# A change to a kernel

A Trainium2 kernel in Tile. Each change is traced through the code before it is run; then its result is given, and at the end why.

## The inputs

From the reference program:

~~~python
D_MODEL = 1024
BATCH = 1
SEQ = 256
DEPTH = 1
CHUNK = 64
EPS = 1e-6
D_MIX = D_MODEL
D_A = D_MIX // 2
A_HEADS = 4
A_HEAD_DIM = D_A // A_HEADS
GMLP_BLOCK = 128
D_B = D_MIX - D_A
B_HEADS = 4
B_KEY_DIM = D_B // B_HEADS
B_VAL_DIM = D_B // B_HEADS
D_BK = B_HEADS * B_KEY_DIM
D_BV = B_HEADS * B_VAL_DIM
D_IN = 2 * D_A + 2 * D_BK + 2 * D_BV
N_GROUPS = 4
EXPERTS_PER_GROUP = 8
N_EXPERTS = N_GROUPS * EXPERTS_PER_GROUP
TOP_K_IN_GROUP = 2
D_EXPERT = D_MODEL // 2
MOE_BLOCK = 256
DEPTH_2 = 2
N_MIXERS = 2
N_NSA_LAYERS = (DEPTH_2 + 1) // 2
N_DIFF_LAYERS = DEPTH_2 // 2
HEAD_DIM = 64
ROPE_DIM = HEAD_DIM // 4
ROPE_THETA = 500000.0
NSA_HEADS = D_MODEL // HEAD_DIM
NSA_GROUPS = 4
NSA_HPG = NSA_HEADS // NSA_GROUPS
CMP_BLOCK = 32
CMP_STRIDE = 16
CMP_HIDDEN = 2 * HEAD_DIM
SEL_BLOCK = 64
SEL_TOPK = 16
WINDOW = 512
NSA_Q_CHUNK = 64
NSA_Q_W = NSA_HEADS * HEAD_DIM
NSA_KV_W = NSA_GROUPS * HEAD_DIM
NSA_IN = NSA_Q_W + 6 * NSA_KV_W + 3 * NSA_HEADS
ATT_BLOCK = 128
def setup_inputs(seed=0):
    out = dict(first_inputs(seed))
    for name, value in second_inputs(seed + 1).items():
        if name != "x":
            out[name + "_2"] = value
    return out
def setup_inputs(seed=0):
    import zlib
    import numpy as np
    out = dict(_drawn_inputs(seed))
    spreads = {}
    factors = {'gmlp_v_gain': 2.845,
     'hgrn_lower_bounds': 5.428,
     'b_group_router': 8.0,
     'b_expert_router': 4.302,
     'ln_mix_g_2': 8.0,
     'ln_mlp_g_2': 2.899,
     'b_ada_2': 2.717,
     'nsa_b_gate_2': 8.0,
     'nsa_q_gain_2': 8.0,
     'nsa_k_gain_2': 8.0,
     'nsa_pe_k_2': 8.0,
     'nsa_pe_v_2': 3.435,
     'diff_q_gain_2': 8.0,
     'diff_k_gain_2': 8.0,
     'diff_lk1_2': 3.779,
     'diff_lq2_2': 8.0,
     'diff_lk2_2': 8.0,
     'diff_subln_g_2': 171.012}
    for name, (base, spread) in spreads.items():
        noise = np.random.default_rng([zlib.crc32(name.encode()), seed]).standard_normal(out[name].shape)
        drawn = base * np.exp(spread * noise) if base else spread * noise
        out[name] = __import__('jax').numpy.asarray(drawn.astype(out[name].dtype))
    for name, factor in factors.items():
        out[name] = (out[name] * factor).astype(out[name].dtype)
    return out
~~~

## The kernel

This version passes the check below. Parts that the changes do not touch are left out, as marked.

~~~python
import itertools
import math
from contextlib import ExitStack
import numpy as np
import concourse.bass as bass
import concourse.tile as tile
from concourse import mybir
from concourse.bass import ds
from concourse.masks import make_identity
from concourse._compat import with_exitstack
F32 = mybir.dt.float32
F32R = mybir.dt.float32r
# ... lines 13 to 19 left out
AX = mybir.AxisListType
PSUM = bass.MemoryType.PSUM
P = 128
T = 256
D = 1024
KD = D // P
# ... lines 26 to 32 left out
def block_kernel(ctx: ExitStack, tc: tile.TileContext, A: dict, out: bass.AP):
    nc = tc.nc
    const = ctx.enter_context(tc.tile_pool(name="const", bufs=1, reuse_waits="tile"))
    ring = ctx.enter_context(tc.tile_pool(name="ring", bufs=RING))
    acc_pool = ctx.enter_context(tc.tile_pool(name="acc", bufs=4, space=PSUM))
    mm_pool = ctx.enter_context(tc.tile_pool(name="mm", bufs=4, space=PSUM))
    split = ctx.enter_context(tc.tile_pool(name="split", bufs=3, reuse_waits="tile"))
    small = ctx.enter_context(tc.tile_pool(name="small", bufs=2, reuse_waits="tile"))
    scratch = ctx.enter_context(tc.tile_pool(name="scratch", bufs=4, reuse_waits="tile"))
    def mm(shape=(P, 512), name="mm"):
        return mm_pool.tile(list(shape), F32, tag="mm", name=name)
    def acc(shape=(P, 512), name="acc"):
        return acc_pool.tile(list(shape), F32, tag="acc", name=name)
    def sc(shape=(P, 512), name="sc"):
        return scratch.tile(list(shape), F32, tag="sc", name=name)
# ... lines 48 to 50 left out
    ident = const.tile([P, P], F32, name="ident")
# ... lines 52 to 58 left out
    def vec_group(items):
# ... lines 60 to 72 left out
        vcols.append(const.tile([P, P], F32, name=f"cols{g}"))
        vused.append(n)
    def vec_columns(g):
        ps = mm(name="vcps")
# ... lines 77 to 103 left out
    def halves(t):
        c = t.shape[2]
        n = max(1, 1024 // c)
        got = []
        for k0 in range(0, t.shape[1], n):
            v = t[:, k0 : min(k0 + n, t.shape[1]), :]
            w = v.shape[1] * c
            hi = split.tile([P, 1024], F32R, tag="whi", name="whi")[:, :w].rearrange("p (k c) -> p k c", c=c)
            lo = split.tile([P, 1024], F32R, tag="wlo", name="wlo")[:, :w].rearrange("p (k c) -> p k c", c=c)
# ... lines 113 to 119 left out
    ada_at = [0, 0, 0.0]
# ... lines 121 to 129 left out
    def ada_tiles(behind=None):
        ada_close()
        v, q, _ = ada_at
# ... lines 133 to 135 left out
        ps = mm(name="adaps")[:, :T]
# ... lines 137 to 153 left out
        nc.vector.tensor_tensor(ada_acc, ada_acc, ps, op=ALU.add)
# ... lines 155 to 171 left out
    def ada_half(behind=None):
        for _ in ada_tiles(behind):
            pass
# ... lines 175 to 179 left out
    def ada_vector(acc):
        ada_close()
        v, q, _ = ada_at
# ... lines 183 to 186 left out
        for kk in range(2):
# ... lines 188 to 192 left out
        ada_at[1] = q + 1
# ... lines 194 to 261 left out
    def norm_chunk(k, r, gain, bias=None):
# ... lines 263 to 273 left out
    def normed(r, gain, bias=None):
        for k in range(KD):
            norm_chunk(k, r, gain, bias)
    def transposed(src, sink, pairs=range(KD // 2)):
        for kk in pairs:
            ps = mm((P, 2, T), name="tps")
            for j in range(2):
                k = 2 * kk + j
                for m in range(2):
                    nc.tensor.transpose(ps[:, j, m * P : (m + 1) * P], src[m][:, k * P : (k + 1) * P], ident)
            sink(kk, ps)
# ... lines 285 to 291 left out
    def proj_T_steps(w, c0, outs, n=512):
# ... lines 293 to 306 left out
    def proj_T(w, c0, outs, n=512):
        for _ in proj_T_steps(w, c0, outs, n):
            pass
    def proj_steps(w, c0, outs, n=512):
        for k0, t in colblock(w, c0, n):
            for k1, hi, lo in halves(t):
                for kk in range(hi.shape[1]):
                    k = k0 + k1 + kk
                    for m in range(2):
                        for i, (a, b) in enumerate(passes((hi, lo), (hT_hi, hT_lo))):
                            nc.tensor.matmul(
                                outs[m],
                                b[:, k, m * P : (m + 1) * P],
                                a[:, kk, :],
                                start=(k == 0 and i == 0),
                                stop=(k == KD - 1 and i == 2),
                            )
                    yield
    def proj(w, c0, outs, n=512):
        for _ in proj_steps(w, c0, outs, n):
            pass
    def rows(w, r0, outs, acts, a0, first, after=None):
# ... lines 329 to 351 left out
    def add_pair(pr, bank, gate=None):
# ... lines 353 to 362 left out
    def closing(banks, gate=None, st=None, each=None):
# ... lines 364 to 377 left out
    def steps(gen, n):
        for _ in range(n):
            if next(gen, 0) is None:
                chains.tick()
    def split_out(parts, kk, ps, scale=None):
        hi, lo = (t[:, kk : kk + ps.shape[1], :] for t in parts)
# ... lines 384 to 389 left out
    def out_early(w, r0, got, gate=None):
# ... lines 391 to 411 left out
    def out_late(w, r0, got, gate=None, st=None, each=None):
# ... lines 413 to 416 left out
    class Chains:
        def __init__(self):
            self.live = []
        def add(self, gen, wait=0):
            self.live.append([wait, gen])
        def tick(self, n=1):
            for c in list(self.live):
                c[0] -= n
                while c[0] <= 0:
                    got = next(c[1], None)
                    if got is None:
                        self.live.remove(c)
                        break
                    c[0] += got
# ... lines 431 to 433 left out
    chains = Chains()
    ready = set()
    def need(what):
        while what not in ready:
            assert chains.live
            chains.tick()
    def ticking(steps, n=1):
        for _ in steps:
            chains.tick(n)
    wr = const.tile([P, KD, 36], F32, name="wr")
    brt = const.tile([P, 36], F32, name="brt")
    with tc.tile_pool(name="pa", bufs=1, reuse_waits="tile") as pa:
        def pt(name, shape=(P, 4, T), tag=None, dt=F32):
# ... lines 447 to 543 left out
        def hgrn():
# ... lines 545 to 565 left out
            br = pt("br", (P, 16, 64), "f")
# ... lines 567 to 633 left out
            outs = []
# ... lines 635 to 695 left out
        ps = mm((P, 4, P), name="wsps")
# ... lines 697 to 723 left out
        for n, _ in enumerate(proj_steps(w_in, 0, ups)):
# ... lines 725 to 775 left out
    with (
        tc.tile_pool(name="more", bufs=MORE, reuse_waits="tile") as more,
        tc.tile_pool(name="pb", bufs=1, reuse_waits="tile") as pb,
        tc.tile_pool(name="pe", bufs=2, reuse_waits="tile") as pe,
    ):
        def bt(name, shape, dt=F32, tag=None):
# ... lines 782 to 843 left out
        def natural(h, behind=None):
            s = slice(h * 512, (h + 1) * 512)
            for m in range(2):
                ps = route[h][m]
                hi = y_hi[:, m, s]
# ... lines 849 to 853 left out
                else:
                    with tc.issue_after(behind.ins):
                        nc.vector.scalar_tensor_tensor(
                            y_lo[:, m, s], ps, r2[:, m : m + 1], hi.bitcast(F32), op0=ALU.mult, op1=ALU.subtract
                        )
        natural(0)
        for _ in range(2):
            ada_half([route["last"]])
# ... lines 862 to 869 left out
        nc.gpsimd.tensor_tensor(gex, lgg[:, :, 0:4], gtop[:, :, 0:1].to_broadcast([P, 2, 4]), op=ALU.subtract)
        nc.scalar.activation(gex, gex, AF.Exp)
        ex2 = bt("ex2", (P, 2, 1))
        nc.gpsimd.tensor_tensor(ex2, etop[:, :, 1:2], etop[:, :, 0:1], op=ALU.subtract)
        nc.scalar.activation(ex2, ex2, AF.Exp)
        def token_weights():
            gsum = bt("gsum", (P, 2, 1))
            with tc.issue_after(first_hot[0].ins):
                nc.vector.tensor_reduce(gsum, gex, axis=AX.X, op=ALU.add)
# ... lines 879 to 881 left out
            nc.vector.reciprocal(w1, den)
# ... lines 883 to 889 left out
            nc.vector.tensor_reduce(rmx, rank, axis=AX.XY, op=ALU.max)
            rps = mm(name="rps")
            nc.tensor.transpose(rps[0:1, 0:P], rmx, ident)
            rtop = bt("rtop", (1, 1))
            nc.vector.tensor_reduce(rtop, rps[0:1, 0:P], axis=AX.X, op=ALU.max)
# ... lines 895 to 898 left out
        tiles = {}
        rings = itertools.cycle([ring] * 2 + [more] * MORE + [ring] * (RING - 2))
        def load_expert(e, part):
            if part == "d" and e == NE - 1:
                v = wd_all[e].rearrange("(k p) c -> p k c", p=P)
                tiles[e, part] = [load(v[:, :, i : i + 512], 512, next(rings)) for i in (0, 512)]
            elif part == "d":
                v = wd_all[e].rearrange("(k p) c -> p k c", p=P)
                tiles[e, part] = [load(v[:, i : i + 2, :], D, next(rings)) for i in (0, 2)]
            else:
                v = (wg_all if part == "g" else wu_all)[e].rearrange("(k p) c -> p k c", p=P)
                tiles[e, part] = [load(v[:, i : i + 4, :], 512, next(rings)) for i in (0, 4)]
# ... lines 911 to 913 left out
        order.append((NE - 1, "d"))
# ... lines 915 to 917 left out
        def past_slots():
            rv = nc.values_load(rint[0:1, 0:1], min_val=0, max_val=T)
            with tc.If(rv > SLOTS):
                rb2 = mm(name="rbps")
                spread(r2, rb2[:, 0:T])
                n2T = [sc((P, 2, T), name="n2T") for _ in range(4)]
                for k in range(KD):
# ... lines 925 to 935 left out
                with tc.For_i(0, NE, 1) as ei:
                    wps = mm(name="owps")
                    for m in range(2):
                        nc.tensor.matmul(
                            wps[:, m * P : (m + 1) * P],
                            over[:, m, 0:1].to_broadcast([P, P]),
                            ident,
# ... lines 943 to 948 left out
                    for part in range(2):
                        wgt = [split.tile([P, 1024], F32R, tag="whi", name="og").bitcast(F32) for _ in range(2)]
                        wut = [split.tile([P, 1024], F32R, tag="wlo", name="ou").bitcast(F32) for _ in range(2)]
# ... lines 952 to 959 left out
                        for f in range(2):
                            gp = mm((P, 2, T), name="ogp")
                            for s, w in enumerate((wgt, wut)):
                                for k in range(KD):
                                    nc.tensor.matmul(
                                        gp[:, s, :],
# ... lines 966 to 968 left out
                                        stop=(k == KD - 1),
                                    )
                            o = oh[:, 2 * part + f, :]
                            nc.scalar.activation(o, gp[:, 0, :], AF.Silu)
                            nc.vector.tensor_tensor(o, o, gp[:, 1, :], op=ALU.mult)
                            nc.vector.tensor_tensor(o, o, wrow, op=ALU.mult)
                    for half in range(2):
                        wdt = []
                        for i in range(2):
# ... lines 978 to 985 left out
                            wdt.append(t)
# ... lines 987 to 1003 left out
        sums = [acc((P, 2, T), name="sums") for _ in range(4)]
# ... lines 1005 to 1008 left out
        def gather(q4):
            hot = pe.tile([P, 2, 4, SLOTS], F32R, tag="hot", name="hot", bufs=1)
# ... lines 1011 to 1017 left out
            if q4 == 0:
                natural(1, one_hot)
                first_hot.append(one_hot)
            xg = pe.tile([P, KD, 4 * SLOTS], F32, tag="xg", name="xg")
            for kk in range(KD // 2):
# ... lines 1023 to 1036 left out
                for j in range(2):
# ... lines 1038 to 1040 left out
                    else:
                        nc.scalar.activation(xg[:, k, :], ps[:, j, :], AF.Copy, scale=g2[:, k : k + 1])
            gathered[q4] = xg
            return hot
        def weigh(q4, hot):
            hw = pe.tile([P, 2, 4, SLOTS], F32, tag="hw", name="hw", bufs=1)
# ... lines 1047 to 1052 left out
            for pr in range(2):
                ps = mm((P, 2, 256), name="wps")
                for m in range(2):
                    nc.tensor.transpose(
                        ps[:, 0, m * P : (m + 1) * P],
                        hw[:, m, 2 * pr : 2 * pr + 2, :].rearrange("p e s -> p (e s)"),
                        ident,
                    )
                sw = pe.tile([P, T], F32, tag="sw", name="sw", bufs=4)
                nc.vector.tensor_copy(sw, ps[:, 0, :])
                weighted[2 * q4 + pr] = sw
        def gate_up(e):
# ... lines 1065 to 1067 left out
            gt, ut = tiles.pop((e, "g")), tiles.pop((e, "u"))
            for s, w in enumerate((gt, ut)):
                for k in range(KD):
                    for j in range(2):
                        nc.tensor.matmul(
# ... lines 1073 to 1076 left out
                            stop=(k == KD - 1 and s == 1),
# ... lines 1078 to 1082 left out
        def hidden_T(h):
            ps = mm((P, 2, 256), name="htps")
            for c in range(2):
                nc.tensor.transpose(ps[:, 0, c * P : (c + 1) * P], h[:, c * P : (c + 1) * P], ident)
            hT = pe.tile([P, 2, P], F32, tag="hT", name="hT")
            nc.scalar.copy(hT, ps[:, 0, :].rearrange("p (c t) -> p c t", c=2))
            return hT
        def down_proj(e, h):
            hT = hidden_T(h)
            dt = tiles.pop((e, "d"))
# ... lines 1093 to 1104 left out
            if e2 == 0:
                ysb[e // 2] = pe.tile([P, D], F32, tag="ysb", name="ysb")
            t = ysb[e // 2]
            nc.vector.tensor_copy(t[e2 * 64 : e2 * 64 + 64, 0:512], dps[0:64, :])
            nc.scalar.copy(t[e2 * 64 : e2 * 64 + 64, 512:1024], dps[64:128, :])
        def combine(pr, after=None, chunks=range(KD)):
# ... lines 1111 to 1122 left out
        def last_expert(h, after):
            hT = hidden_T(h)
            t = ysb[NE // 2 - 1]
            for half, w in enumerate(tiles.pop((NE - 1, "d"))):
# ... lines 1127 to 1139 left out
                done = nc.scalar.copy(t[64:128, c0 + 256 : c0 + 512], dps[64:128, 0:256])
                held["first"] = {"act": done}
# ... lines 1142 to 1147 left out
        for e in range(NE + 1):
# ... lines 1149 to 1166 left out
            if e == 8:
                with ExitStack() as es:
                    for ins in (silu, prod, loaded[-1]):
                        es.enter_context(tc.issue_after(ins.ins))
                    def kt_(name, shape, dt=F32):
                        return const.tile(list(shape), dt, name=name)
                    identb = kt_("identb", (P, P), BF16)
                    nc.vector.tensor_copy(identb, ident)
                    cmask = kt_("cmask", (P, 2, P), BF16)
                    nc.gpsimd.memset(cmask, 0.0)
                    for i in range(2):
                        nc.gpsimd.affine_select(
                            cmask[:, i, :], cmask[:, i, :], pattern=[[-1, P]], compare_op=ALU.is_ge, fill=NEG, base=0, channel_multiplier=1
# ... lines 1180 to 1207 left out
                    def rope_tables(name, gain):
                        g = sc((P, 16), name="rg")
                        nc.sync.dma_start(g, gain[:, 0:16].to_broadcast([P, 16]))
# ... lines 1211 to 1221 left out
                    scale = 0.125
                    nkg = A["nsa_k_gain_2"][0]
                    rt_q = rope_tables("q", A["nsa_q_gain_2"])
                    rt_ks = rope_tables("ks", nkg[1:2, :])
                    rt_kw = rope_tables("kw", nkg[2:3, :])
# ... lines 1227 to 1235 left out
                    for i in (0, 3):
                        nc.vector.tensor_scalar(gains[:, i : i + 1], gains[:, i : i + 1], scale, None, op0=ALU.mult)
                    g_q, g_ks, g_kw, g_dq, g_dk = (gains[:, i : i + 1] for i in range(5))
# ... lines 1239 to 1265 left out
                    for i, nme in enumerate(("lq1", "lk1", "lq2", "lk2")):
# ... lines 1267 to 1271 left out
                    nc.vector.tensor_reduce(ls, lp, axis=AX.X, op=ALU.add)
                    nc.scalar.activation(ls, ls, AF.Exp)
                    nlam = kt_("nlam", (P, 1))
                    nc.vector.tensor_tensor(nlam, ls[:, 1:2], ls[:, 0:1], op=ALU.subtract)
# ... lines 1276 to 1278 left out
                    bgate = kt_("bgate", (P, 48))
                    nc.sync.dma_start(bgate, A["nsa_b_gate_2"].to_broadcast([P, 48]))
                    fin = col("fin")
                    finsq = kt_("finsq", (P, KD, 2))
# ... lines 1283 to 1285 left out
        last_expert(prev, closing(sums, st=st))
    pc = ctx.enter_context(tc.tile_pool(name="pc", bufs=1, reuse_waits="tile"))
    pw = ctx.enter_context(tc.tile_pool(name="pw", bufs=4, reuse_waits="tile"))
    rate[0] = 0.0
    def ct(name, shape, dt=F32, tag=None, **kw):
        return pc.tile(list(shape), dt, name=name, tag=tag or name, **kw)
    def n8(name, dt=F32):
        return pc.tile([P, 2048], dt, tag="n8", name=name, bufs=2)
    def modulation(lay, part, ln):
        v = 6 * lay + part
        ada_until(v + 2)
        a = small.tile([P, KD], F32, tag="moda", name="moda")
# ... lines 1298 to 1302 left out
    def head_norm(ps, n, dst):
# ... lines 1304 to 1307 left out
        nc.vector.tensor_reduce(ss[:, :n], sq[:, : n * 64].rearrange("p (h d) -> p h d", d=64), axis=AX.X, op=ALU.add)
# ... lines 1309 to 1320 left out
    def heads_T(src, dst, gain, more=None):
        def sink(kk, ps):
            d = dst[:, 2 * kk : 2 * kk + 2, :]
            if more is not None:
                nc.vector.tensor_scalar(d, ps, gain, more, op0=ALU.mult, op1=ALU.mult)
            elif kk % 2:
                nc.vector.tensor_scalar(d, ps, gain, None, op0=ALU.mult)
            else:
                nc.scalar.activation(d, ps, AF.Copy, scale=gain)
        transposed([src[:, m] for m in range(2)], sink, range(dst.shape[1] // 2))
    def scores(q_t, k_t):
        ps = mm(name="scores")
        nc.tensor.matmul(ps[:, 0:256], q_t[:, P:T], k_t, start=True, stop=False)
        nc.tensor.matmul(ps[:, 256:384], q_t[:, 0:P], k_t[:, 0:P], start=False, stop=False)
        nc.tensor.matmul(ps[:, P : 3 * P], identb, cmask.rearrange("p a b -> p (a b)"), start=False, stop=True)
# ... lines 1336 to 1362 stand in the diff
        for j in range(9):
            rate[0] = 0.0
            if j < 8:
                hp = [mm((P, 2, T), name="hp") for _ in range(2)]
                proj_T(w_i, j * 512, hp)
                both = n8("hid", F32R).rearrange("p (a k t) -> p a k t", a=2, k=4)
                for i in range(2):
                    r = sc((P, 2, T), name="relu")
                    nc.scalar.activation(r, hp[i], AF.Relu)
                    hi = both[:, 0, 2 * i : 2 * i + 2, :]
                    nc.scalar.activation(hi, r, AF.Square)
                    nc.vector.tensor_tensor(r, r, r, op=ALU.mult)
                    nc.vector.tensor_tensor(both[:, 1, 2 * i : 2 * i + 2, :], r, hi.bitcast(F32), op=ALU.subtract)
                if ada_at[0] < vectors:
                    ada_vector(ada_sum)
            if pend is not None:
# ... lines 1379 to 1381 left out
                for c in (0, 2):
                    if c == 2 and ada_at[0] < vectors:
                        ada_vector(ada_sum)
# ... lines 1385 to 1387 left out
    gain, bias = modulation(0, 0, col("lnx", 0, 8))
    nc.vector.tensor_tensor(gain, gain, fin, op=ALU.mult)
    means = small.tile([P, 2, 2], F32, name="means", tag="means")
    roots = small.tile([P, 2, 2], F32, name="roots", tag="roots")
    nc.vector.tensor_scalar(means[:, 0, :], st.ps[:, :, 0], 1.0 / D, EPS, op0=ALU.mult, op1=ALU.add)
    nc.vector.tensor_scalar(means[:, 1, :], st.ps[:, :, 1], 1.0 / D, None, op0=ALU.mult)
    mean = nc.vector.scalar_tensor_tensor(
        means[:, 1, :], means[:, 0, :], EPS, means[:, 1, :], op0=ALU.mult, op1=ALU.add
    )
    root = nc.gpsimd.tensor_tensor(roots[:, 1, :], means[:, 1, :], mhalf[:, 0:2], op=ALU.pow)
    with tc.issue_after(root.ins):
        nc.gpsimd.tensor_tensor(roots[:, 0, :], means[:, 0, :], mhalf[:, 0:2], op=ALU.pow)
    hold(dve=mean)
    both = mm((P, 2, T), name="rbps")
# ... lines 1402 to 1408 stand in the diff
        for m in range(2):
            head_norm(qp[m], 8, qn[:, m])
        yield 5
        flat = qn.rearrange("p m h d -> p m (h d)")
        qcTs[i] = ct("qcT", (P, 4, T))
        heads_T(flat, qcTs[i], col("qg"), scale)
# ... lines 1415 to 1431 stand in the diff
            for j in range(2):
                for m in range(2):
                    nc.tensor.transpose(
                        ps[:, j, m * P : (m + 1) * P],
# ... lines 1436 to 1442 stand in the diff
    def blocks(ps):
        kcv = ct("kcv", (P, 2, 512), tag="qcT")
        for m in range(2):
            nc.scalar.copy(kcv[:, m, :], ps[m])
        yield 2
        zp = n8("zp").rearrange("p (s g t) -> p s g t", s=2, g=4)
        for s in range(2):
            for gp in range(2):
                ps = mm(name="zps")
                for m in range(2):
                    nc.tensor.transpose(
                        ps[:, m * P : (m + 1) * P], kcv[:, m, s * 256 + gp * P : s * 256 + (gp + 1) * P], ident
                    )
                for j in range(2):
                    r = slice(j * 64, (j + 1) * 64)
                    nc.scalar.copy(zp[0:64, s, 2 * gp + j, :], ps[r, 0:T])
                    nc.vector.tensor_copy(zp[64:128, s, 2 * gp + j, 0 : T - 1], ps[r, 1:T])
                yield 1
        hid = []
        wt1 = [load(A[w1][0].rearrange("(k p) c -> p k c", p=P), P) for w1 in ("nsa_w_ck1_2", "nsa_w_cv1_2")]
        for s, pe_n in enumerate(("pek", "pev")):
# ... lines 1464 to 1473 left out
            yield 4
# ... lines 1475 to 1479 left out
            ex = ct("cex", (P, 60))
            nc.scalar.activation(ex, hp[:, 0:60], AF.Exp, scale=-1.0)
            nc.vector.tensor_scalar(ex, ex, 1.0, None, op0=ALU.add)
            nc.vector.reciprocal(ex, ex)
            h = ct(f"chid{s}", (P, 4, 16))
# ... lines 1485 to 1491 left out
            hid.append(h)
        yield 1
        cps = mm(name="kcps")
        nc.tensor.matmul(cps[0:64, 0:64], hid[0].rearrange("p g c -> p (g c)"), w2[:, 0, :], start=True, stop=True)
        csq = ct("csq", (64, 64), tag="pcm")
        css = ct("css", (64, 1))
        nc.scalar.activation(csq, cps[0:64, 0:64], AF.Square, accum_out=css)
        cr = ct("cr", (64, 1))
        nc.vector.tensor_scalar(css, css, 1.0 / 64, EPS, op0=ALU.mult, op1=ALU.add)
        nc.gpsimd.tensor_tensor(cr, css, mhalf[0:64, 0:1], op=ALU.pow)
        kcn = ct("kcn", (64, 2, 64), tag="pcm")
        for b in range(2):
            nc.vector.tensor_scalar(kcn[:, b, :], cps[0:64, 0:64], cr, None, op0=ALU.mult)
        yield 2
        kct_ps = mm(name="kctps")
        nc.tensor.transpose(kct_ps[:, 0:64], kcn.rearrange("p b d -> p (b d)"), ident[0:64, 0:64])
        kct = ct("kct", (P, 4, 16))
# ... lines 1509 to 1513 left out
        for t in range(2):
            rep = ct("crep", (P, 2, 4, 16), tag="pcm")
# ... lines 1516 to 1525 left out
    pcT = ct("pcT", (P, 2, T))
    def compressed(t):
# ... lines 1528 to 1537 left out
        pcm = ct("pcm", (P, 2, 8, 16))
        cmx = ct("cmx", (P, 2, 8, 1))
        nc.vector.tensor_tensor(pcm, csp, bm, op=ALU.mult)
        nc.vector.tensor_tensor(pcm, pcm, bneg[:, :, None, :].to_broadcast([P, 2, 8, 16]), op=ALU.add)
        nc.vector.tensor_reduce(cmx, pcm, axis=AX.X, op=ALU.max)
        nc.vector.tensor_tensor(pcm, pcm, cmx.to_broadcast([P, 2, 8, 16]), op=ALU.subtract)
        nc.scalar.activation(pcm, pcm, AF.Exp)
        nc.vector.tensor_reduce(cmx, pcm, axis=AX.X, op=ALU.add)
        nc.vector.reciprocal(cmx, cmx)
        for m in range(2):
            g = gate[:, 8 * t : 8 * t + 8, 0, m : m + 1]
            nc.vector.tensor_tensor(cmx[:, m], cmx[:, m], g, op=ALU.mult)
        nc.vector.tensor_tensor(pcm, pcm, bm, op=ALU.mult)
        nc.vector.tensor_tensor(pcm, pcm, cmx.to_broadcast([P, 2, 8, 16]), op=ALU.mult)
        yield 4
        ps = mm((P, 2, T), name="pcps")
        for m in range(2):
            nc.tensor.transpose(ps[:, 0, m * P : (m + 1) * P], pcm[:, m].rearrange("p h c -> p (h c)"), ident)
        nc.scalar.copy(pcT[:, t, :], ps[:, 0, :])
        ready.add(("pc", t))
    def compressed_branch(ps):
        yield from blocks(ps)
        for t in range(2):
# ... lines 1561 to 1637 stand in the diff
            nc.tensor.matmul(o, heads, pcT[:, i // 4, :], start=False, stop=True)
            split_out(out_parts(i), i % 4, o[:, None, :])
            ready.add(("po", i))
    def attention(units, probs, outs, tail, work):
        units = list(units)
        got = {}
        for j in range(len(units) + 2):
# ... lines 1645 to 1652 stand in the diff
        def early():
            for i in range(n):
                need((name, i))
            return oT[0]
        def late(c):
            for i in range((4 + c) * n // 4, (6 + c) * n // 4):
                need((name, i))
            return oT[1]
        return early, late
    def second_queries():
        qp = [acc(name="qp") for _ in range(2)]
        yield from proj_steps(w_n, 512, qp)
        chains.add(queries(1, qp))
        yield
    w_o = A["nsa_w_out_2"][0]
    second = second_queries()
# ... lines 1669 to 1682 stand in the diff
    st = Stats()
    out_late(w_o, 512, late, mods[2], st)
    modulated(st, 0, 3, col("lnm", 0, 8))
    st = Stats()
# ... lines 1687 to 1696 stand in the diff
        for m in range(2):
            head_norm(ps[m], 8, n[:, m])
        rope(n, tabs, 8)
        yield 8
        heads_T(n.rearrange("p m h d -> p m (h d)"), dst[i], gain)
        ready.add((name, i))
    def dproj(i):
        for c0, tabs, gain, dst, name in ((1024, rt_dk, g_dk, dkT, "dk"), (0, rt_dq, g_dq, dqTs, "dq")):
            ps = [acc(name="dps") for _ in range(2)]
            yield from proj_steps(w_d, c0 + i * 512, ps)
            chains.add(dheads(ps, i, tabs, gain, dst, name))
        ps = [acc(name="dps") for _ in range(2)]
        yield from proj_steps(w_d, 2048 + i * 512, ps)
        for m in range(2):
            nc.scalar.copy(dv[:, m, i * 512 : (i + 1) * 512], ps[m])
        ready.add(("dv", i))
    def diff_probs(h):
        nm = pw.tile([P, 2, 2], F32, tag="nm", name="dnm")
        s = pw.tile([P, 2, 2], F32, tag="sm", name="dsm")
        need(("dk", h // 4))
        need(("dq", h // 4))
        ps = []
        for c in range(2):
            r = slice(c * 64, (c + 1) * 64)
            ps.append(exps(scores(dqT[r, h, :], dkT[h // 4][r, h % 4, :]), nm[:, c], s[:, c]))
        nc.vector.reciprocal(s[:, 1, :], s[:, 1, :])
        nc.vector.scalar_tensor_tensor(s[:, 1, :], s[:, 1, :], nlam, s[:, 0, :], op0=ALU.mult, op1=ALU.mult)
        if h % 2 == 0:
            deps[h // 2] = pw.tile([P, 2, 2], F32, tag="deps", name="deps")
        nc.vector.scalar_tensor_tensor(
            deps[h // 2][:, h % 2, :], s[:, 0, :], EPS, s[:, 0, :], op0=ALU.mult, op1=ALU.mult
        )
        for j, a, z in BLOCKS:
            nc.vector.scalar_tensor_tensor(
                ps[0][:, a:z], ps[1][:, a:z], s[:, 1, j : j + 1], ps[0][:, a:z], op0=ALU.mult, op1=ALU.add
            )
        return ps[0]
    dob = {}
# ... lines 1735 to 1741 stand in the diff
        o = dob[h // 2]
        vc = slice(h * P, (h + 1) * P)
        nc.tensor.matmul(o[:, j, 0, :], pt[:, 0:P], dv[:, 0, vc], start=(j == 0), stop=False)
        nc.tensor.matmul(o[:, j, 1, :], pt[:, P:T], dv[:, 0, vc], start=False, stop=False)
        nc.tensor.matmul(o[:, j, 1, :], pt[:, T : 3 * P], dv[:, 1, vc], start=False, stop=(j == 1))
    def diff_tail(h):
        if h % 2:
            chains.add(diff_heads(h // 2))
    def diff_heads(i):
        o = dob.pop(i)
        don = ct("don", (P, 2, 2, P), tag=("vblk", "pcT")[i % 2])
# ... lines 1753 to 1755 left out
        nc.vector.tensor_reduce(ss, sq, axis=AX.X, op=ALU.add)
        nc.vector.scalar_tensor_tensor(ss, ss, 1.0 / P, deps.pop(i), op0=ALU.mult, op1=ALU.add)
# ... lines 1758 to 1760 left out
        yield 4
        parts = out_parts(2 * i)
        ps = mm((P, 2, T), name="tps")
        for j in range(2):
            for m in range(2):
                nc.tensor.transpose(ps[:, j, m * P : (m + 1) * P], don[:, j, m, :], ident)
        split_out(parts, 2 * i % 4, ps, subg)
        ready.add(("do", i))
    w_o = A["diff_w_out_2"][0]
    second = dproj(1)
# ... lines 1771 to 1777 stand in the diff
            steps(first, (1, 1, 2, 2)[j - 6])
    rate[0] = 0.0
    ticking(dproj(0))
    attention([(h,) for h in range(8)], diff_probs, diff_out, diff_tail, work)
    steps(first, 99)
    ada_until(11)
    rate[0] = 0.0
    st = Stats()
    out_late(w_o, 512, late, mods[8], st)
    modulated(st, 1, 3, col("lnm", 8, 8))
    def result(pr):
        ps = mm((P, 2, 2, P), name="fin")
        for m in range(2):
            for j in range(2):
                nc.tensor.transpose(ps[:, m, j, :], res[:, 2 * pr + j, m * P : (m + 1) * P], ident)
        o = sc((P, 2, 2 * P), name="fout")
        nc.scalar.copy(o, ps.rearrange("p m j c -> p m (j c)"))
# ... lines 1795 to 1807 left out
_OUT = (1, T, D)
def kernel(**inputs):
    import concourse.bacc as bacc
    from concourse.bass_utils import run_bass_kernel_spmd
    nc = bacc.Bacc("TRN2", target_bir_lowering=False, num_devices=1, dynamic_dma_scratch_size=1024)
    arrays, args = {}, {}
    for name in _INS:
        a = np.ascontiguousarray(inputs[name])
        arrays[f"in_{name}_dram"] = a
        args[name] = nc.dram_tensor(
            f"in_{name}_dram", a.shape, mybir.dt.from_np(a.dtype), kind="ExternalInput"
# ... lines 1819 to 1824 left out
~~~

## The check

Each version is built for the chip and then run in the instruction-level simulator with its race detector on. The run must end, and the outputs must be finite and agree with the reference within bounds. A version can fail by a data race, a semaphore race, a deadlock, NaN or inf, wrong values, a read of memory that it has not written, or a refusal by the build. The simulator fills memory that was never written with NaN and refuses most reads of bytes that still belong to an earlier tile. Tile gives a tile its slot at its first write; tiles of one tag take their slots in the order in which the code first writes them, while other ready work may be reordered; a deadlock over slots is found when the kernel is built.

## Change 1, to the kernel above

~~~diff
--- before.py
+++ after.py
@@ -1336,27 +1336,25 @@
         return ps
     BLOCKS = ((1, 0, 256), (0, 256, 384))
     def exps(ps, nm, s):
-        p = pw.tile([P, 384], F32, tag="p", name="p")
+        p = pw.tile([P, 512], F32, tag="p", name="p")[:, 0:384]
         for i, a, z in BLOCKS:
             nc.vector.tensor_reduce(nm[:, i : i + 1], ps[:, a:z], axis=AX.X, op=ALU.max, negate=True)
         for i, a, z in BLOCKS:
             nc.scalar.activation(p[:, a:z], ps[:, a:z], AF.Exp, bias=nm[:, i : i + 1], accum_out=s[:, i : i + 1])
         return p
-    def weights_T(p, i):
+    def weights_T(p):
         ps = mm(name="ptps")
         nc.tensor.transpose(ps[:, 0:P], p[:, 256:384], ident)
         nc.tensor.transpose(ps[:, P : 2 * P], p[:, 0:P], ident)
         nc.tensor.transpose(ps[:, 2 * P : 3 * P], p[:, P : 2 * P], ident)
-        t = pw.tile([P, 384], F32, tag="pt", name="pt", bufs=2)
-        if i % 2:
-            nc.scalar.copy(t, ps[:, 0:384])
-        else:
-            nc.vector.tensor_copy(t, ps[:, 0:384])
+        t = pw.tile([P, 512], F32, tag="pt", name="pt", bufs=2)[:, 0:384]
+        nc.scalar.copy(t, ps[:, 0:384])
         return t
     def mlp(lay, close, vectors=0):
-        ada_sum = ct("adasum", (P, D))
-        if vectors and ada_at[1]:
-            ada_half()
+        if vectors:
+            ada_sum = ct("adasum", (P, D), tag="klo")
+            if ada_at[1]:
+                ada_half()
         w_i, w_o = A["w_mlp_in_2"][lay], A["w_mlp_out_2"][lay]
         banks = [acc((P, 2, T), name="mlp") for _ in range(4)]
         pend = None
@@ -1402,7 +1400,7 @@
     spread(roots[:, 1, :], both[:, 0, :])
     normed(both[:, 0, :], gain, bias)
     w_n = A["nsa_w_in_2"][0]
-    qrT = ct("qrT", (P, KD, T), tag="t8")
+    q2 = ct("q2", (P, 16, T), F32R, tag="t16")
     qcTs = {}
     def queries(i, qp):
         qn = ct("qn", (P, 2, 8, 64), tag=f"on{i}")
@@ -1415,17 +1413,27 @@
         ready.add(("qc", i))
         rope(qn, rt_q, 8)
         yield 4
-        heads_T(flat, qrT[:, 4 * i : 4 * i + 4, :], g_q)
-        ready.add(("qr", i))
-    kvb = ct("kvb", (P, 3072))
-    kT = [kvb[:, 1024 * br : 1024 * (br + 1)].rearrange("p (g t) -> p g t", g=4) for br in range(2)]
-    vv = [kvb[:, 2048 + 512 * br : 2560 + 512 * br].rearrange("p (m c) -> p m c", m=2) for br in range(2)]
+        def sink(kk, ps):
+            for b in range(2):
+                hi, lo = (slice(64 * r, 64 * r + 64) for r in (b, 1 - b))
+                q = q2[:, 8 * i + 4 * kk + b : 8 * i + 4 * kk + b + 3 : 2, :]
+                nc.scalar.activation(q[hi], ps[hi], AF.Copy, scale=g_q[hi, :])
+                nc.vector.scalar_tensor_tensor(
+                    q[lo], ps[hi], g_q[hi, :], q[hi].bitcast(F32), op0=ALU.mult, op1=ALU.subtract
+                )
+            for n in range(2):
+                ready.add(("qr", 4 * i + 2 * kk + n))
+        transposed([flat[:, m] for m in range(2)], sink, range(2))
+    k_hi = ct("k_hi", (P, 4, 2, T), F32R, tag="kv8")
+    k_lo = ct("k_lo", (P, 4, 2, T), F32R, tag="klo")
+    vvb = ct("vv", (P, 2, 2, 256), tag="kv4")
+    vv = [vvb[:, br] for br in range(2)]
     def keys(br, ps, tabs, gain):
         kr = n8("kr").rearrange("p (m g b d) -> p m g b d", m=2, g=4, b=4)
         for m in range(2):
             head_norm(ps[m], 4, kr[:, m, :, 0, :])
         rope(kr[:, :, :, 0, :], tabs, 4)
-        nc.vector.tensor_copy(kr[:, :, :, 1, :], kr[:, :, :, 0, :])
+        nc.scalar.copy(kr[:, :, :, 1, :], kr[:, :, :, 0, :])
         yield 5
         for gp in range(2):
             ps = mm((P, 2, T), name="ktps")
@@ -1436,7 +1444,11 @@
                         kr[:, m, 2 * gp + j, 0:2, :].rearrange("p b d -> p (b d)"),
                         ident,
                     )
-            nc.scalar.activation(kT[br][:, 2 * gp : 2 * gp + 2, :], ps, AF.Copy, scale=gain)
+            hi = k_hi[:, 2 * gp : 2 * gp + 2, br, :]
+            nc.scalar.activation(hi, ps, AF.Copy, scale=gain)
+            nc.vector.scalar_tensor_tensor(
+                k_lo[:, 2 * gp : 2 * gp + 2, br, :], ps, gain, hi.bitcast(F32), op0=ALU.mult, op1=ALU.subtract
+            )
         ready.add(("k", br))
     kblk = ct("kblk", (P, 4, 2, 16))
     vblk = ct("vblk", (P, 2, 8, 64))
@@ -1561,77 +1573,118 @@
             while ("qc", t) not in ready or "gate" not in ready:
                 yield 1
             yield from compressed(t)
-    kv = [acc(name="kcv") for _ in range(2)]
-    for n, _ in enumerate(proj_steps(w_n, 1024, kv)):
+    gate = ct("gate", (P, 16, 3, 2))
+    def block_kcv():
+        kv = [acc(name="kcv") for _ in range(2)]
+        yield from proj_steps(w_n, 1024, kv)
+        chains.add(compressed_branch(kv))
+    def block_q():
+        qp = [acc(name="qp") for _ in range(2)]
+        yield from proj_steps(w_n, 0, qp)
+        chains.add(queries(0, qp))
+    def block_kv():
+        kv = [acc(name="kv") for _ in range(2)]
+        yield from proj_steps(w_n, 1536, kv)
+        for m in range(2):
+            nc.scalar.copy(vv[0][:, m, :], kv[m][:, 256:512])
+        chains.add(keys(0, kv, rt_ks, g_ks))
+    def block_k():
+        kv = [acc(name="kv") for _ in range(2)]
+        yield from proj_steps(w_n, 2048, [t[:, :256] for t in kv], 256)
+        chains.add(keys(1, kv, rt_kw, g_kw))
+    def block_v():
+        vw = [acc(name="vw") for _ in range(2)]
+        yield from proj_steps(w_n, 2304, [t[:, :304] for t in vw], 304)
+        glog = ct("glog", (P, 2, 48))
+        for m in range(2):
+            nc.scalar.copy(vv[1][:, m, :], vw[m][:, 0:256])
+            nc.vector.tensor_tensor(glog[:, m, :], vw[m][:, 256:304], bgate, op=ALU.add)
+        nc.scalar.activation(glog, glog, AF.Exp, scale=-1.0)
+        nc.vector.tensor_scalar(glog, glog, 1.0, None, op0=ALU.add)
+        for m in range(2):
+            nc.vector.reciprocal(gate[:, :, :, m], glog[:, m, :].rearrange("p (h b) -> p h b", b=3))
+        ready.add("gate")
+    first = block_kcv()
+    for n, _ in enumerate(first):
         if n == 2:
             spread(roots[:, 0, :], both[:, 1, :])
     for k in range(KD):
         nc.vector.scalar_tensor_tensor(
             res[:, k, :], res[:, k, :], fin[:, k : k + 1], both[:, 1, :], op0=ALU.mult, op1=ALU.mult
         )
-    chains.add(compressed_branch(kv))
     rate[0] = 0.0
-    qp = [acc(name="qp") for _ in range(2)]
-    ticking(proj_steps(w_n, 0, qp))
-    chains.add(queries(0, qp))
-    kv = [acc(name="kv") for _ in range(2)]
-    ticking(proj_steps(w_n, 1536, kv))
-    for m in range(2):
-        nc.scalar.copy(vv[0][:, m, :], kv[m][:, 256:512])
-    chains.add(keys(0, kv, rt_ks, g_ks))
-    kv = [acc(name="kv") for _ in range(2)]
-    ticking(proj_steps(w_n, 2048, [t[:, :256] for t in kv], 256), 0.5)
-    chains.add(keys(1, kv, rt_kw, g_kw))
-    vw = [acc(name="vw") for _ in range(2)]
-    ticking(proj_steps(w_n, 2304, [t[:, :304] for t in vw], 304), 0.6)
-    glog = ct("glog", (P, 2, 48))
-    for m in range(2):
-        nc.scalar.copy(vv[1][:, m, :], vw[m][:, 0:256])
-        nc.vector.tensor_tensor(glog[:, m, :], vw[m][:, 256:304], bgate, op=ALU.add)
-    nc.scalar.activation(glog, glog, AF.Exp, scale=-1.0)
-    nc.vector.tensor_scalar(glog, glog, 1.0, None, op0=ALU.add)
-    gate = ct("gate", (P, 16, 3, 2))
-    for m in range(2):
-        nc.vector.reciprocal(gate[:, :, :, m], glog[:, m, :].rearrange("p (h b) -> p h b", b=3))
-    ready.add("gate")
+    for block, n in ((block_q, 1), (block_kv, 1), (block_k, 0.5), (block_v, 0.6)):
+        ticking(block(), n)
     state = {}
     oT = {}
-    def pair_probs(i, br):
-        need(("qr", i // 4))
-        need(("k", br))
-        nm = pw.tile([P, 2, 2], F32, tag="nm", name="nm")
+    def pair_probs(i, m):
+        need(("qr", i))
+        need(("k", 0))
+        need(("k", 1))
+        nm = pw.tile([P, 4], F32, tag="nm", name="nm")
         s = pw.tile([P, 2, 2], F32, tag="sm", name="sm")
-        halves = [slice(b * 64, (b + 1) * 64) for b in range(2)]
-        ps = [exps(scores(qrT[r, i, :], kT[br][r, i // 2, :]), nm[:, b], s[:, b]) for b, r in enumerate(halves)]
-        return ps, s
+        n = (m + 1) * P
+        q = slice(m * P, n)
+        g = i // 2
+        p = []
+        for b in range(2):
+            if m == 1 or b == 0:
+                ps = mm((P, 4 - 2 * m, n), name="scores")
+                p.append(pw.tile([P, 512], F32, tag="p", name="p").rearrange("p (a k) -> p a k", k=n))
+            v = ps if m == 1 else ps[:, 2 * b : 2 * b + 2, :]
+            h = 2 * i + b
+            nc.tensor.matmul(v, q2[:, h, q], k_hi[:, g, :, 0:n], start=(m == 1 or b == 0), stop=False)
+            nc.tensor.matmul(v, q2[:, h, q], k_lo[:, g, :, 0:n], start=False, stop=False)
+            nc.tensor.matmul(v[:, :, m * P : n], identb, cmask, start=False, stop=(m == 1 or b == 1))
+            if m == 0 and b == 0:
+                continue
+            a0 = 2 * b * m
+            nc.vector.tensor_reduce(nm[:, a0 : 2 * b + 2], ps, axis=AX.X, op=ALU.max, negate=True)
+            for a in range(a0, 2 * b + 2):
+                nc.scalar.activation(
+                    p[-1][:, a - a0, :], ps[:, a - a0, :], AF.Exp, bias=nm[:, a : a + 1],
+                    accum_out=s[:, a // 2, a % 2 : a % 2 + 1],
+                )
+        p = [t[:, a, :] for t in p for a in range(t.shape[1])]
+        return p, s
     def out_parts(i):
         if i % 4 == 0:
             v = n8("oT", F32R).rearrange("p (a k t) -> p a k t", a=2, k=4)
             oT[i // 4] = (v[:, 0], v[:, 1])
         return oT[i // 4]
-    def pair_out(i, br, got):
-        ps, s = got
-        if br == 0:
+    def pair_out(i, m, got):
+        p, s = got
+        if m == 1:
             state[i] = acc((P, T), name="opair")
-        o = state[i]
+        o = state[i][:, m * P : (m + 1) * P]
         c = slice((i // 2) * 64, (i // 2 + 1) * 64)
         nc.vector.reciprocal(s, s)
-        nc.vector.tensor_tensor(s, s, gate[:, 2 * i : 2 * i + 2, 1 + br, :], op=ALU.mult)
-        for b, p in enumerate(ps):
-            for m, a, z in BLOCKS:
-                nc.vector.tensor_scalar(p[:, a:z], p[:, a:z], s[:, b, m : m + 1], None, op0=ALU.mult)
-        pts = [weights_T(p, n) for n, p in enumerate(ps)]
-        for k, q in ((0, slice(0, T)), (1, slice(P, T))):
-            for b, pt in enumerate(pts):
-                nc.tensor.matmul(
-                    o[b * 64 : (b + 1) * 64, q],
-                    vv[br][:, k, c],
-                    pt[:, (0, T)[k] : (T, 3 * P)[k]],
-                    start=(br == 0 and k == 0),
-                    stop=False,
-                )
-    def pair_tail(i, br):
-        if br == 1:
+        nc.vector.tensor_tensor(s, s, gate[:, 2 * i : 2 * i + 2, 1:3, m], op=ALU.mult)
+        for a in range(4):
+            nc.vector.tensor_scalar(p[a], p[a], s[:, a // 2, a % 2 : a % 2 + 1], None, op0=ALU.mult)
+        blocks = [(a, k) for a in range(4) for k in range(m + 1)]
+        pts = {}
+        for n in range(0, len(blocks), 4):
+            ps = mm((P, 4, P), name="ptps")
+            for x, (a, k) in enumerate(blocks[n : n + 4]):
+                nc.tensor.transpose(ps[:, x, :], p[a][:, k * P : (k + 1) * P], ident)
+            t = pw.tile([P, 4, P], F32, tag="pt", name="pt", bufs=2)
+            nc.scalar.copy(t, ps)
+            for x, key in enumerate(blocks[n : n + 4]):
+                pts[key] = t[:, x, :]
+        yield
+        for br in range(2):
+            for k in range(m + 1):
+                for b in range(2):
+                    nc.tensor.matmul(
+                        o[b * 64 : (b + 1) * 64, :],
+                        vv[br][:, k, c],
+                        pts[2 * b + br, k],
+                        start=(m == 1 and br == 0 and k == 0),
+                        stop=False,
+                    )
+    def pair_tail(i, m):
+        if m == 0:
             need(("pc", i // 4))
             o = state.pop(i)
             heads = vblk[:, i // 4, 2 * (i % 4) : 2 * (i % 4) + 2, :].rearrange("p h d -> p (h d)")
@@ -1645,8 +1698,11 @@
             if j < len(units):
                 got[j] = probs(*units[j])
             if 0 <= j - 1 < len(units):
-                outs(*units[j - 1], got.pop(j - 1))
+                o = outs(*units[j - 1], got.pop(j - 1))
+                next(o)
             work(j)
+            if 0 <= j - 1 < len(units):
+                next(o, None)
             if 0 <= j - 2 < len(units):
                 tail(*units[j - 2])
     def got(name, n):
@@ -1669,14 +1725,14 @@
     early, late = got("po", 4)
     first = out_early(w_o, 0, early, mods[2])
     def work(j):
-        chains.tick(2)
-        if j < 5:
-            steps(second, 2)
+        chains.tick(3)
+        if 1 <= j < 5:
+            steps(second, 3)
         elif j >= 10:
             steps(first, 1)
-        if 3 <= j < 9:
+        if 4 <= j < 11:
             ada_half()
-    attention([(i, br) for i in range(8) for br in range(2)], pair_probs, pair_out, pair_tail, work)
+    attention([(i, m) for i in range(8) for m in (1, 0)], pair_probs, pair_out, pair_tail, work)
     steps(first, 99)
     ada_until(5)
     rate[0] = 0.0
@@ -1687,10 +1743,9 @@
     mlp(0, lambda banks: closing(banks, mods[5], st), 10)
     modulated(st, 1, 0, col("lnx", 8, 8))
     w_d = A["diff_w_in_2"][0]
-    dqT = ct("dqT", (P, KD, T), tag="t8")
-    dvk = ct("dvk", (P, 3072), tag="kvb")
-    dv = dvk[:, :2048].rearrange("p (m d) -> p m d", m=2)
-    dkT = [dvk[:, 2048:3072].rearrange("p (k t) -> p k t", k=4), ct("dkT1", (P, 4, T), tag="qcT")]
+    dqT = ct("dqT", (P, KD, T), tag="t16")
+    dv = ct("dv", (P, 2, D), tag="kv8")
+    dkT = [ct("dkT0", (P, 4, T), tag="kv4"), ct("dkT1", (P, 4, T), tag="qcT")]
     dqTs = [dqT[:, 0:4, :], dqT[:, 4:8, :]]
     def dheads(ps, i, tabs, gain, dst, name):
         n = ct("qn", (P, 2, 8, 64), tag=f"on{i}")
@@ -1735,7 +1790,8 @@
     deps = {}
     def diff_out(h, p):
         assert ("dv", h // 4) in ready
-        pt = weights_T(p, h)
+        pt = weights_T(p)
+        yield
         j = h % 2
         if j == 0:
             dob[h // 2] = acc((P, 2, 2, P), name="dob")
@@ -1771,7 +1827,7 @@
     early, late = got("do", 2)
     first = out_early(w_o, 0, early, mods[8])
     def work(j):
-        chains.tick(2)
+        chains.tick(1)
         if j < 4:
             steps(second, 7)
         elif j >= 6:
~~~

### Trace

1. Hunks in order.
- `exps`, `weights_T`: "p" and "pt" grow to 512 columns; the copy goes to ScalarE only.
- `mlp`: `ada_sum` only if `vectors`, now on tag "klo".
- `qrT` (t8) becomes `q2`, (P,16,T) F32R, tag "t16".
- `queries`: new `sink` writes hi/lo halves into `q2`; `kvb` becomes `k_hi` (kv8), `k_lo` (klo), `vvb` (kv4).
- `keys`: one copy moves to ScalarE; output split into `k_hi`, `k_lo`.
- Projections wrapped in generators; `gate` declared earlier.
- `pair_probs`, `pair_out`, `pair_tail`: units are (i, m); new PSUM shapes, start flags, 4 blocks per "pt"; `pair_out` yields.
- `attention`: `outs` runs in two parts around `work(j)`.
- `work`: new tick counts and `ada_half` range; order m = 1, 0.
- Diff layer: `dqT` t16, `dv` kv8, `dkT0` kv4; `diff_out` yields; `chains.tick(1)`.

2. `sink` indices. Slice start `8i+4kk+b`, length 3, step 2: two heads. i=0,kk=0: b=0 gives 0,2; b=1 gives 1,3. i=1,kk=1,b=1 gives 13,15. Chunk k holds head 2k on partitions 0:64 and 2k+1 on 64:128; `ps[hi]` with hi = b picks that head. `q[hi]` gets the rounded value, `q[lo]` the remainder. All 16 heads are written on all 128 partitions. ("qr", 4i+2kk+n) names pair 0..7, matching `need(("qr", i))` and `h = 2*i+b`.

3. Legality of `scalar_tensor_tensor(q[lo], ps[hi], g_q[hi,:], q[hi]...)`. One PSUM tensor input. The SBUF inputs `g_q[hi]` and `q[hi]` start on the same partition, which is what the Trainium skill, "VectorE: DVE Perf Modes", says the back end compares. The output starts 64 partitions away and spans 64, the form of `tensor_copy(zp[64:128,...], ps[r, 1:T])` with r = 0:64. It follows the ScalarE read of the same bank through its dependence on `q[hi]`.

4. Score algebra. `kr[..., 0:2, :]` is duplicated, so both partition halves of `k_hi`/`k_lo` hold the same key. Contracting 128 partitions: (q_hi + q_lo)·k_hi, then (q_hi + q_lo)·k_lo; the sum is the full product. g = i//2: pair 0,1 (heads 0..3) use group 0; pair 7 uses group 3. Correct.

5. Score shapes and flags. m=1: `ps` (P,2,256) per b, 512 fp32, one bank; moving `k_hi[:, g, :, 0:256]` is 512 columns. Mask goes to `v[:, :, 128:256]` with `cmask` (P,2,128). m=0: `ps` (P,4,128), halves by b. b=0 starts; b=1 has `start=False` onto columns 256:512. The Trainium skill, "PSUM — Partial Sum Buffer", states that a first matmul clears the bits of the whole bank on the quadrants written and a later flagless one overwrites where clear. All four quadrants are written, so b=1 overwrites, then accumulates.

6. Does `cmask` fit both placements? Both slices come from one pattern: keep where partition − column ≥ 0, causal for the diagonal block. In the old `scores` both slices landed on diagonal blocks; here too (m=0 keys 0:128, m=1 keys 128:256). WINDOW 512 > 256 and 4 selection blocks < 16, so both branches are plain causal.

7. Statistics. m=1: a0 = 0 then 2; `nm[:,0:2]`, `nm[:,2:4]`; each `p` viewed (P,2,256). m=0: one reduce to `nm[:,0:4]`, one `p` viewed (P,4,128). Index a = 2b+br in both; `s[:, b, br]` meets `gate[:, 2i:2i+2, 1:3, m]`, shape (P,2,2) as (head, branch). All four `s` entries are written before `reciprocal`.

8. `pair_out`. m=1: 8 blocks, two "pt" tiles, exactly `bufs=2`; m=0: one. `pts[2b+br, k]` is [key, query]; `vv[br][:, k, c]` is [key, 64]. First matmuls at m=1, br=0, k=0 start for b=0 (quadrants 0,1) and b=1 (quadrants 2,3), columns 128:256. The m=0 unit follows and overwrites columns 0:128 at clear bits, then adds br=1. The tail adds the compressed term over all 256 set columns.

9. Slot order for "pt". Between `next(o)` and `next(o, None)` only `work(j)` runs, which allocates no "pt"; the readers are emitted before the next unit's copies. For "p" (4 slots): m=1 takes 2, m=0 takes 1; live at most 3 to 5 over a window, and the releasing transposes of unit j−1 are emitted in trip j, while probs(j) needs only p(j−1)+p(j) = 3. "nm"/"sm": at most 2 live of 4.

10. "acc" (4 banks). Trips 1..3 run 9 steps of `second` (8 yields plus the last), adding `queries(1)` at j=3; j=4 finds it exhausted and only ticks. `qp` holds 2, `state[0]` from j=1 to its tail at j=3, `state[1]` from j=3. The PE matmuls for `state[1]` come in `next(o, None)`, 4 live at most. `qp` frees at `head_norm` in trip 4. From j=10 `out_early` holds banks; its lines are left out, and state lifetimes (allocate at odd j, free two trips later) equal the old ones.

11. Tag "qcT", one slot: `kcv`, `qcT0`, `qcT1`, and later `dkT1`. `qcT1` is written after 5 ticks of `queries(1)`, at j≥4, and needs `compressed(0)` reads done; the tail at j=3 runs `need(("pc",0))` first, so those reads are already emitted. `early` needs po 0,1.. inside `steps(first,1)` from j=10; chunks po0..3 are added at tails j=3,5,7,9, in time.

12. Tag "klo". `k_lo` is (P,4,2,256)×4 B = 8 KiB, last read at pair 7; `ada_sum` 4 KiB is first written in `mlp(0)`, afterwards. For `mlp(1)` with vectors=0, `ada_at[0] < 0` is false, so the unbound name is not reached. `ada_half` now runs 7 times (j=4..10) against 6; `ada_until(5)` and the `ada_at[1]` test follow, with bodies left out.

13. Space. Added per partition: t16 16 KiB, kv8 8, klo 8, kv4 4 = 36; removed t8 8, kvb 12, adasum 4 = 24. "p" +512 B×4, "pt" +512 B×2 = 3 KiB. Net +15 KiB in `pc`/`pw`, opened after the expert pools close. The total cannot be formed from the printed lines.

14. Diff layer. `dv` (P,2,1024) is 8 KiB in kv8; `dkT0` 4 KiB in kv4; `dqT` 8 KiB in t16; all written after the previous occupants' last reads. `dproj(1)` has 24 yields plus the final part; 4×7 = 28 steps finish at j=3, so ("dv",1) holds before `diff_out(4)` at j=5. With `tick(1)`, readiness is still forced by `need`. `dob` i is allocated at j=2i+1 and its chain added at j=2i+3, with the PSUM reads run at the first tick (wait 0 − 1 ≤ 0), so slower ticks delay only the transposes. "don" alternates two tags: chain 0 starts j=4, resumes about j=7; chain 2 starts j=8, after its readers.

15. Weighing. No printed line shows a certain fault. Possible ones, in order met: SBUF growth of 15 KiB or an F32R operand rule at build; a slot cycle on "acc" with the unseen `out_early`. The riskiest new access is the flagless m=0 write into `state[i][:, 0:128]`, closed by `start=(m == 1 and br == 0 and k == 0)` with unit order (1, 0). The forecast is a pass.

Verdict before the run: it passes the check (chance of passing: 62 in 100).

### Result

The version passed the check.

## Why change 1 passed

A near version failed with a data race:

~~~text
PsumBankConflict: PSUM bank conflict (core 0): PE WRITE(scores_5289) and the earlier PE WRITE(scores_5289) both use PSUM bank 4, partitions 0-31, and nothing orders them: the earlier instruction is PE instruction #2946 and engine PE is only synchronized with PE instructions through #2913. PSUM collision: two Tensor Engine matmuls from different row tiles (stationary operands at SBUF partitions 0 and 64, tiling mode 64x128) write the same PSUM bank quadrant (partitions 0-127 and 0-127) without ordering. The PE array runs different row tiles of one tiling mode concurrently; on trn2 this is NRT error 1004 (PSUM_COLLISION) at 4 or more fp32 columns per matmul and silently wrong sums at 1-2 colum [cut]
~~~

From that version to this one:

~~~diff
--- before.py
+++ after.py
@@ -1635,5 +1635,5 @@
             h = 2 * i + b
             nc.tensor.matmul(v, q2[:, h, q], k_hi[:, g, :, 0:n], start=(m == 1 or b == 0), stop=False)
-            nc.tensor.matmul(v, q2[64 * b : 64 * b + 64, h, q], k_lo[64 * b : 64 * b + 64, g, :, 0:n], start=False, stop=False)
+            nc.tensor.matmul(v, q2[:, h, q], k_lo[:, g, :, 0:n], start=False, stop=False)
             nc.tensor.matmul(v[:, :, m * P : n], identb, cmask, start=False, stop=(m == 1 or b == 1))
             if m == 0 and b == 0:
~~~

The riskiest place is the m=0 unit of `pair_probs`. There both heads share one tile, `ps = mm((P, 4 - 2 * m, n), name="scores")`, of shape (P,4,128): 512 fp32, one bank, with b=0 in columns 0:256 and b=1 in 256:512.

In the near version the second matmul contracted only `q2[64 * b : 64 * b + 64, h, q]` against `k_lo` on the same 64 partitions. That puts b=0 in the row tile at partition 0 and b=1 in the one at partition 64. The message names exactly this: stationary operands at partitions 0 and 64, tiling mode 64x128, both writing bank 4 of a "scores" tile. Both writes name one tile, `scores_5289`, and these two `k_lo` matmuls are the only printed matmuls that write one "scores" tile from both row tiles. At m=1 each b has its own tile.

The rule comes from the message, and the Trainium skill, "PSUM — Partial Sum Buffer", agrees: different row tiles may not write one bank at the same time, and software must order them. Disjoint columns do not help.

`nc.tensor.matmul(v, q2[:, h, q], k_lo[:, g, :, 0:n], ...)` spans all 128 partitions, as does the `k_hi` matmul before it. No 64-row tile writes the shared bank, and the product keeps the lo·lo term. The earlier kernel did use 64-row operands, but `scores` took a fresh `mm` tile per head. A chip run: not run.

The trace in hindsight. Steps 4 and 5 examined the shared m=0 bank and the 128-partition contraction, but never tested for row tiles in one bank; step 15 named another access as riskiest.

Step 9, "live at most 3 to 5": three "p" tiles are live, of 4 slots.

Step 10, "`qp` frees at `head_norm` in trip 4": the ninth step of `second`, in trip 3, runs `chains.add(queries(1, qp))` and yields None, so `steps` ticks at once and `head_norm` is emitted in trip 3.

Step 10, "j=4 finds it exhausted and only ticks": `next(gen, 0)` returns 0 when exhausted, so those three steps do not tick; the step holds only for the `chains.tick(3)` at the head of `work`.



Steps 10, 12 and 13 rested on left-out lines. The pass settles SBUF space, F32R legality and "acc" slots.

To carry over. When a change packs the outputs of several heads into one PSUM tile, check the partition range of each matmul's operands: 64-row operands starting at partitions 0 and 64 are different row tiles and, in one tiling mode, must not write the same PSUM bank quadrant unordered, even in disjoint columns.
